# A change to a kernel

A Trainium2 kernel in raw Bass. Each change is traced through the code before it is run; then its result is given, and at the end why.

## The inputs

From the reference program:

~~~python
D_MODEL = 1024
BATCH = 1
SEQ = 256
DEPTH = 2
HEAD_DIM = 64
N_HEADS = D_MODEL // HEAD_DIM
MIX_WIDTH = N_HEADS * HEAD_DIM
N_MIXERS = 3
Q_BLOCK = 128
ROPE_THETA = 10000.0
EPS = 1e-6
NEG_INF = -1e30
BIG = 1e30
SCALE = HEAD_DIM ** -0.5
NSA_KV_HEADS = 4
NSA_CMP_LEN = 32
NSA_CMP_STRIDE = 16
NSA_SLC_LEN = 64
NSA_TOPK = 16
NSA_WINDOW = 512
NSA_Q_BLOCK = 64
A_IN = MIX_WIDTH + 6 * NSA_KV_HEADS * HEAD_DIM + 3 * N_HEADS + MIX_WIDTH
SWA_KV_HEADS = 2
SWA_WINDOW = 128
B_IN = MIX_WIDTH + 2 * SWA_KV_HEADS * HEAD_DIM + MIX_WIDTH
C_IN = 3 * MIX_WIDTH + N_HEADS + MIX_WIDTH
DEPTH_2 = 1
CHUNK = 64
N_META = 16
QBLK = 128
SB_HEADS = 8
SB_HEAD_DIM = D_MODEL // SB_HEADS
DF_HEADS = 8
DF_HEAD_DIM = D_MODEL // (2 * DF_HEADS)
SB_W = SB_HEADS * SB_HEAD_DIM
DF_QK_W = DF_HEADS * 2 * DF_HEAD_DIM
DF_V_W = DF_HEADS * 2 * DF_HEAD_DIM
IN_W = 3 * SB_W + 2 * DF_QK_W + DF_V_W
D_FF = -(-(8 * D_MODEL) // (3 * 256)) * 256
_drawn_inputs = setup_inputs
def setup_inputs(seed=0):
    out = dict(first_inputs(seed))
    for name, value in second_inputs(seed + 1).items():
        if name != "x":
            out[name + "_2"] = value
    return out
def setup_inputs(seed=0):
    import zlib
    import numpy as np
    out = dict(_drawn_inputs(seed))
    spreads = {}
    factors = {'norm_gains': 6.056,
     'a_q_gain': 8.0,
     'a_k_gain': 8.0,
     'a_cmp_pos': 3.177,
     'b_q_gain': 8.0,
     'b_k_gain': 8.0,
     'b_sinks': 64.0,
     'b_gate_2': 22.488,
     'lam_q1_2': 24.248,
     'subln_g_2': 71.064,
     'meta_2': 8.0,
     'norm_mix_g_2': 8.0,
     'w_gate_2': 4.451,
     'lam_k1_2': 7.657,
     'lam_q2_2': 8.0,
     'lam_k2_2': 8.0,
     'w_br_sb_2': 5.866,
     'norm_ffn_g_2': 8.0,
     'w_ffn_gate_2': 3.647,
     'w_ffn_up_2': 3.422,
     'w_ffn_down_2': 3.42}
    for name, (base, spread) in spreads.items():
        noise = np.random.default_rng([zlib.crc32(name.encode()), seed]).standard_normal(out[name].shape)
        drawn = base * np.exp(spread * noise) if base else spread * noise
        out[name] = jnp.asarray(drawn.astype(out[name].dtype))
    for name, factor in factors.items():
        out[name] = (out[name] * factor).astype(out[name].dtype)
    return out
~~~

## The kernel

This version passes the check below. Parts that the changes do not touch are left out, as marked.

~~~python
from contextlib import ExitStack
import numpy as np
import concourse.bass as bass
from concourse import mybir
F = mybir.dt.float32
R = mybir.dt.float32r
B16 = mybir.dt.bfloat16
I32 = mybir.dt.int32
ACT = mybir.ActivationFunctionType
ALU = mybir.AluOpType
X = mybir.AxisListType.X
P = 128
D = 1024
T = 256
KT = D // P
HD = 64
NH = 16
EPS = 1e-6
NEG = -1e30
META = 16
# ... lines 21 to 25 left out
RING = 4
SLOT = 1024
COL = (0, P + MP)
W_H = 2 * P + MP + P
KEYS = 2 * P + MP
C_ID, C_CB, C_CM, C_BM, C_IF, C_END = 0, 128, 160, 192, 200, 232
# ... lines 32 to 37 left out
    for tt in range(2):
# ... lines 39 to 56 left out
def weight_plan(w):
    chunks = []
    first = {}
    count = [0]
# ... lines 61 to 65 left out
    def tm(name, m, c0, width=512):
        v = m.rearrange("(a p) n -> p a n", p=P)
        for half in range(2):
            add(name, v[:, 4 * half:4 * half + 4, c0:c0 + width], 4, width, 2, "rows")
    def out_panels(name, m):
        v = m.rearrange("(a p) n -> p a n", p=P)
        for half in range(2):
# ... lines 73 to 79 left out
    for j, n in enumerate(("a_c", "a_s", "a_w")):
        tm(n, a, 1024 + 512 * j)
    add("a_gl", a.rearrange("(a p) n -> p a n", p=P)[:, :, 2560:2608], KT, 48, 1, "rows")
    for j in range(4):
# ... lines 84 to 91 stand in the diff
    tm("sv", c, 2048)
    tm("sv", c, 2560)
# ... lines 94 to 119 left out
def program(nc, io, out):
    chunks, first, NSUB = weight_plan(io)
# ... lines 122 to 125 left out
    with ExitStack() as ctx:
# ... lines 127 to 131 left out
        h_hi = sb("h_hi", [P, KT, W_H], R)
        h_lo = sb("h_lo", [P, KT, W_H], R)
# ... lines 134 to 140 left out
        tmp = sb("tmp", [P, 1792])
        cst = sb("cst", [P, C_END])
# ... lines 143 to 149 left out
        ps = [ctx.enter_context(nc.psum_tensor(f"bank{i}", [P, 512], F)) for i in range(8)]
        S = {}
# ... lines 152 to 166 left out
        ident = cst[:, C_ID:C_ID + P]
# ... lines 168 to 176 left out
        qr = ar[:, 0:2048].rearrange("p (t n) -> p t n", t=2)
        zs = ar[:, 2048:4096].rearrange("p (a n) -> p a n", a=8)
        kd = [ar[:, 4096 + 1024 * i:5120 + 1024 * i].rearrange("p (t g u d) -> p t g u d", t=2, g=4, u=2) for i in range(4)]
        kT = [ar[:, 8192 + 1280 * i:9472 + 1280 * i].rearrange("p (g n) -> p g n", g=5) for i in range(2)]
        kT_pos = ar[:, 8192:10752].rearrange("p (k n) -> p k n", k=2)[:, :, 1024:1280]
        vv = [ar[:, 12288 + 512 * i:12800 + 512 * i].rearrange("p (t n) -> p t n", t=2) for i in range(2)]
# ... lines 183 to 188 left out
        vblk = [ar[:, 512 * i:512 * i + 512] for i in range(2)]
        pc = ar[:, 1024:1536]
        pcT = ar[:, 1536:2048]
# ... lines 192 to 205 left out
        sm = small
        st_ss = sm[:, 744:760].rearrange("p (n t h) -> p n t h", n=4, t=2)
        st_var, st_rs = sm[:, 8:16], sm[:, 16:24]
        rp_ss, rp_va, rp_rs = sm[:, 24:32], sm[:, 32:40], sm[:, 40:48]
        gate = sm[:, 48:144].rearrange("p (t b h) -> p t b h", t=2, b=3)
        nmax = sm[:, 144:208]
        sums = sm[:, 208:272]
        facs = sm[:, 272:336]
        cmx, csum, cf0 = sm[:, 336:368], sm[:, 368:400], sm[:, 400:432]
# ... lines 215 to 219 left out
        meta_in = ar[0:META, 5120:6144]
        mt = ar[:, 7168:7296].rearrange("p (a n) -> p a n", a=KT)
        lam = sm[:, 482:490]
        hbias = sm[:, 490:506]
# ... lines 224 to 229 stand in the diff
        pos_i = sb("pos_i", [P, 2], I32)
        xg = tmp[:, 128:192].rearrange("p (g c) -> p g c", g=4)[:, :, 0:CMP]
        cmx_ps = ps[2][:, 64:144].rearrange("p (g c) -> p g c", g=5)[:, :, 0:CMP]
        xh = tmp[:, 0:64].rearrange("p (g c) -> p g c", g=4)[:, :, 0:CMP]
# ... lines 234 to 240 left out
        def q8(tt, p):
            return qr[:, tt, 512 * p:512 * p + 512].rearrange("p (h d) -> p h d", d=HD)
# ... lines 243 to 261 left out
        def bc(ap, shape, at):
            return ap.unsqueeze(at).broadcast_to(shape)
        ctx.enter_context(nc.allow_low_precision(reason="float32r halves of exact splits"))
        block = ctx.enter_context(nc.Block())
        JOBS = (
            [(qt, (a, a + 1), brs) for a in range(0, NH, 2) for qt, brs in ((1, (0,)), (1, (1,)), (0, (0, 1)))],
            [(qt, hs, (0,)) for a in range(0, NH, 4) for qt, hs in ((1, (a, a + 1)), (1, (a + 2, a + 3)), (0, (a, a + 1, a + 2, a + 3)))],
        )
        J0 = (0, len(JOBS[0]))
# ... lines 271 to 279 stand in the diff
        def pt_done(j):
            return ("pt_dve", j // 3 + 1) if j % 3 == 2 else ("pt_sb", j + 1 - (j + 1) // 3)
# ... lines 282 to 284 left out
        def _(sp):
            xd = io["x"].rearrange("b (t p) d -> p (b t) d", p=P)
            sp.dma_start(xres[:, 0, :], xd[:, 0, :]).then_inc(S["ld_x0"], 16)
            def rows(dst, src):
# ... lines 289 to 334 left out
        def _(pe):
            mm = nc.tensor.matmul
# ... lines 337 to 346 left out
            def tm_half(s, j, kt, xh_, xl_, banks, width=512, k_first=0, k_last=KT - 1, free=None):
                wh, wl = split(w_hi, s), split(w_lo, s)
                for i, (lh, ll) in enumerate(zip(xh_(kt), xl_(kt))):
# ... lines 350 to 352 left out
                    if i < 2:
                        last = three(o, lh, ll, wh[:, j, :], wl[:, j, :], kt == k_first, kt == k_last)
# ... lines 355 to 362 stand in the diff
                        last = tm_half(s, j, rows * q + j, xh_, xl_, banks, width)
                    last.then_inc(S["sub_used"], 1)
# ... lines 365 to 370 left out
            hx = lambda t: lambda kt: [t[:, kt, COL[i]:COL[i] + P] for i in range(2)]
# ... lines 372 to 383 left out
            def first_panel(n, name_s, banks, meta=None):
                x_ = [hx(h_hi), hx(h_lo)] if meta is None else [hxm(h_hi), hxm(h_lo)]
                def rows(q, i):
                    s = name_s + q
                    wh, wl = split(w_hi, s), split(w_lo, s)
                    for j in range(2):
                        kt = 2 * q + j
# ... lines 391 to 407 left out
                for q in range(4):
                    if q % 2 == 0:
                        pe.wait_ge(S["n_lo"], 4 * n + 2 + q // 2 + 1)
                    rows(q, 1).then_inc(S["sub_used"], 1)
            def head_transposes(e0, phase, srcs):
                for e, src in enumerate(srcs, e0):
                    if phase == 0 and 4 <= e < 8:
                        pe.wait_ge(S["tq_c"], e - 3)
                    elif e >= 4:
                        pe.wait_ge(S["tq_dve"], 8 + e - 3 if phase else e - 7)
                    for j, t in enumerate(src):
                        last = nc.tensor.transpose(tbank(e)[:, P * j:P * j + P], t, ident)
# ... lines 420 to 425 stand in the diff
                for f in range(a, b):
                    if f >= 2:
                        pe.wait_ge(S["z_free"], 8 * phase + f - 1)
                    fm_tile(z0 + f, hq(0), hq(1), ps[f % 2][:, 0:T])
            def attention(phase, z0):
                jobs, j0 = JOBS[phase], J0[phase]
                n = len(jobs)
                def scores(j):
# ... lines 434 to 442 stand in the diff
                    if qt:
                        if phase:
                            mm(rows[:, :, 0:P], not_after, bc(far, [P, nb, P], 1), start=False, stop=False, skip_group_check=True)
                    for k in (k_hi, k_lo):
                        for i, h in enumerate(heads):
                            last = mm(b[:, wide * i:wide * i + wide], q_st[:, h // 2, h % 2, P * qt:P * qt + P],
# ... lines 449 to 458 stand in the diff
                        pe.wait_ge(S[sem], count)
                    for i in range(4):
                        last = nc.tensor.transpose(ps[4 + j % 2][:, P * i:P * i + P], tmp[:, 512 * (j % 3) + P * i:512 * (j % 3) + P * i + P], ident)
# ... lines 462 to 476 stand in the diff
                    sem, count = pt_done(j0 + j)
# ... lines 478 to 484 stand in the diff
                            for kt in range(qt + 1):
                                for i in (i0, i0 + 1):
                                    h = heads[i]
                                    lo, c = 64 * (h % 2), T * (h // 2 % 2) + P * qt
                                    g = h // KV[phase]
# ... lines 490 to 506 stand in the diff
                        pv(j - LAG - 1)
            def out_projection(n, ready, base, step, s0, x, hi_lo):
                th, tl = hi_lo
                for q in range(4):
                    if q < 2:
                        pe.wait_ge(S[ready], base + step * (q + 1))
# ... lines 513 to 516 left out
                def rows(q, tt):
                    s = s0 + 4 + q
                    wh, wl = split(w_hi, s), split(w_lo, s)
                    for j in range(2):
                        kt = 4 + 2 * (q % 2) + j
                        last = three(ps[2 * (q // 2) + tt][:, :], x(th)(kt)[tt], x(tl)(kt)[tt], wh[:, j, :], wl[:, j, :], False, kt == KT - 1)
                    return last
                for q in range(4):
                    if q < 2:
                        pe.wait_ge(S[ready], base + step * (q + 3))
# ... lines 527 to 530 left out
                for q in range(4):
                    rows(q, 1).then_inc(S["sub_used"], 1)
# ... lines 533 to 543 left out
            pe.wait_ge(S["rp_free"], 6)
            pe.wait_ge(S["rp_act"], 6)
# ... lines 546 to 563 left out
            z_tiles(0, za, 1, 2)
            pe.wait_ge(S["rp_free"], 8)
            pe.wait_ge(S["rp_act"], 8)
# ... lines 567 to 573 stand in the diff
            pe.wait_ge(S["cm_posw"], 1)
            cm_out = [cmx_ps[64 * k:64 * k + 64] for k in range(2)]
            for l in range(16):
                for k in range(2):
# ... lines 578 to 584 stand in the diff
            pe.wait_ge(S["ld_w2"], 16)
            mm(ps[3][0:64, 0:64], hidT[0:64].rearrange("p g c -> p (g c)"), w2[0:64], start=True, stop=True)
# ... lines 587 to 592 left out
            nc.tensor.transpose(ps[3][:, 256:320], kcd, ident[0:64, 0:64]).then_inc(S["cm_ps3"], 1)
            z_tiles(0, za, 5, 6)
            pe.wait_ge(S["cm_kt"], 1)
            for qt in range(2):
                for h in range(NH):
                    last = mm(ps[4 + qt][:, 32 * h:32 * h + 32], q_st[:, h // 2, h % 2, P * qt:P * qt + P],
                              kc[:, h // 4].rearrange("p i c -> p (i c)"), start=True, stop=True)
            last.then_inc(S["cm_s"], 1)
# ... lines 601 to 621 stand in the diff
            first_panel(2, first["sv"], (0, 1, 2), "m_h")
            pe.wait_ge(S["n_lo"], 12)
            tm_panel(first["sv"] + 4, hxm(h_hi), hxm(h_lo), (4, 5, 6))
# ... lines 625 to 629 left out
            def z_scores(quad, hh):
# ... lines 631 to 636 left out
                rows = b[:, :].rearrange("p (a n) -> p a n", n=T)
                mm(rows[:, :, 0:P], not_after, bc(far, [P, 2, P], 1), start=True, stop=True)
                mm(b[:, 0:T], skT[:, h, 0:P], sqT[:, h, :], start=False, stop=True, skip_group_check=True)
                mm(b[:, T:T + P], skT[:, h, COL[1]:COL[1] + P], sqT[:, h, P:T], start=False, stop=True, skip_group_check=True).then_inc(S["zb_ps"], 1)
# ... lines 641 to 757 left out
                fm_tile(first["gate"] + f, hq(0), hq(1), ps[f % 2][:, 0:T])
# ... lines 759 to 879 left out
        def _(act):
            nxt = [0]
            A = nc.scalar.activation
            def split_hi_to(n):
                while nxt[0] < min(n, NSUB):
                    s = nxt[0]
                    c = sub_of[s][0]
                    act.wait_ge(S[f"raw{c % RAW}"], 16 * (c // RAW + 1))
                    if s >= RING:
                        act.wait_ge(S["sub_used"], s - RING + 1)
                    nc.scalar.copy(split(w_hi, s), rawsub(s)[0]).then_inc(S["hi_ready"], 1)
                    nxt[0] += 1
# ... lines 892 to 915 left out
            def head_item(done, bank, nq, v_dst, v_src, nth, free_need):
                act.wait_ge(S["sub_used"], done)
                if v_dst is not None:
                    i = nc.scalar.copy(v_dst, v_src)
                    if nq == 0:
                        i.then_inc(S["rp_act"], 1)
                        return
                    i.then_inc(S["act"], 1)
                if free_need:
                    act.wait_ge(S["rp_sum"], free_need)
                A(tmp[:, 1024:1024 + nq], ps[bank][:, 0:nq], ACT.Square).then_inc(S["rp_act"], 1)
# ... lines 927 to 934 left out
            def q_hi(e, base, tt, half):
                act.wait_ge(S["tq_ps"], base + e + 1)
                b = tbank(e)[:, :].rearrange("p (a n) -> p a n", a=4)
                for u, (lo, inc) in enumerate(((0, "act"), (64, "tq_hi"))):
                    nc.scalar.copy(q_st[lo:lo + 64, 4 * half:4 * half + 4, u, P * tt:P * tt + P], b[lo:lo + 64]).then_inc(S[inc], 1)
            def key_hi(e, base, br, tt, groups):
                act.wait_ge(S["tq_ps"], base + e + 1)
                b = tbank(e)[:, 0:P * groups].rearrange("p (a n) -> p a n", a=groups)
                nc.scalar.copy(k_hi[:, 0:groups, br, P * tt:P * tt + P], b).then_inc(S["tq_hi"], 1)
            def z_tanh(phase, z0, f):
                act.wait_ge(S["sub_used"], z0 + f + 1)
                A(zs[:, f, :], ps[f % 2][:, 0:T], ACT.Tanh, scale=0.5).then_inc(S["z_t"], 1)
            def attention(phase, z0):
# ... lines 948 to 958 stand in the diff
                        if v >= 2:
                            act.wait_ge(S["pv"], j0 + v - 1)
                        k = v % 2
                        nc.scalar.copy(xn[:, 512 * k:512 * k + 512], ps[4 + k][:, :]).then_inc(S["pt_sb"], 1)
                    if j < n:
                        qt, heads, brs = jobs[j]
                        w = P * (qt + 1)
                        act.wait_ge(S["s_max"], j0 + j + 1)
# ... lines 967 to 978 stand in the diff
                        for f in (2 * q, 2 * q + 1):
# ... lines 980 to 988 left out
            act.dma_start(cst[:, :], io["c_keep"]).then_inc(S["ld_cst"], 16)
# ... lines 990 to 1001 left out
            A(tmp[:, 0:128], tmp[:, 128:256], ACT.Sin).then_inc(S["staged"], 1)
# ... lines 1003 to 1021 left out
            A(sm[:, 48:144], sm[:, 48:144], ACT.Tanh, scale=0.5).then_inc(S["gl_t"], 1)
# ... lines 1023 to 1029 left out
            A(xg, xg, ACT.Tanh, scale=0.7978845608028654).then_inc(S["cm_t"], 1)
            for i in range(4):
                key_hi(8 + i, 0, i // 2, i % 2, 4)
# ... lines 1033 to 1059 stand in the diff
            for j in range(2):
                split_hi_to(first["sv"] + 4 * j + 4 + RING - 1)
# ... lines 1062 to 1064 left out
            for f in range(8):
                split_hi_to(first["sq"] + f + RING)
                act.wait_ge(S["sub_used"], first["sq"] + f + 1)
                A(sqT[:, f, :], ps[f % 4][:, 0:T], ACT.Copy, scale=float(P) ** -0.5).then_inc(S["fm_act"], 1)
            def z_exp(quad, hh):
# ... lines 1070 to 1073 left out
                A(l, ps[ZB[hh]][:, 0:l.shape[-1]], ACT.Abs).then_inc(S["zb_abs"], 1)
                act.wait_ge(S["zb_abs"], 2 * (5 * quad + hh) + 1)
                A(l, l, ACT.Exp, scale=-1.0).then_inc(S["zb_abs"], 1)
            def z_logs(quad):
                act.wait_ge(S["zb_abs"], 10 * quad + 10)
                for hh in range(5):
                    A(zb_log(hh), zb_log(hh), ACT.Ln, bias=1.0).then_inc(S["zb_ln"], 1)
# ... lines 1081 to 1208 left out
            for tt in range(2):
                for half in range(2):
                    act.wait_ge(S["x_new"], 13 + 2 * tt + half)
                    A(xn[:, D * tt + 512 * half:D * tt + 512 * half + 512], xres[:, tt, 512 * half:512 * half + 512], ACT.Square, scale=float(D) ** -0.5,
                      accum_out=osd[:, 44 + 2 * tt + half:45 + 2 * tt + half]).then_inc(S["fin_sq"], 1)
# ... lines 1214 to 1220 left out
        def _(dve):
# ... lines 1222 to 1224 left out
            def link(ins):
                chain[0] += 1
                ins.then_inc(S["dve"], 1)
                dve.wait_ge(S["dve"], chain[0])
            def split_lo_to(n):
                while nxt[0] < min(n, NSUB):
                    s = nxt[0]
                    dve.wait_ge(S["hi_ready"], s + 1)
                    if s >= RING:
                        dve.wait_ge(S["sub_used"], s - RING + 1)
                    V.tensor_tensor(split(w_lo, s), rawsub(s)[0], split(w_hi, s).bitcast(F), ALU.subtract).then_inc(S["lo_ready"], 1)
                    nxt[0] += 1
# ... lines 1237 to 1250 left out
            def rope_item(i, done_act, bank, heads, tab, tt, out, norm_i):
# ... lines 1252 to 1257 left out
                    V.tensor_scalar(rp_va[:, 0:heads], rp_ss[:, 0:heads], 1.0 / HD, EPS, ALU.mult, ALU.add).then_inc(S["rp_sum"], 1)
# ... lines 1259 to 1264 left out
                V.tensor_tensor(t2[:, :, 32:64], b[:, :, 0:32], bc(Sn[:, 32:64], [P, heads, 32], 1), ALU.mult).then_inc(S["rp_free"], 1)
# ... lines 1266 to 1272 left out
            def q_lo(e, base, hi_at, tt, half):
                dve.wait_ge(S["tq_hi"], hi_at + 1)
                b = tbank(e)[:, :].rearrange("p (a n) -> p a n", a=4)
                for u, (lo, to) in enumerate(((0, 64), (64, 0))):
                    dst = q_st[to:to + 64, 4 * half:4 * half + 4, u, P * tt:P * tt + P]
                    hi_ = q_st[lo:lo + 64, 4 * half:4 * half + 4, u, P * tt:P * tt + P]
                    V.tensor_tensor(dst, b[lo:lo + 64], hi_.bitcast(F), ALU.subtract).then_inc(S["tq_dve" if u else "dve"], 1)
                chain[0] += 1
            def key_lo(e, hi_at, br, tt, groups):
                dve.wait_ge(S["tq_hi"], hi_at + 1)
                b = tbank(e)[:, 0:P * groups].rearrange("p (a n) -> p a n", a=groups)
                V.tensor_tensor(k_lo[:, 0:groups, br, P * tt:P * tt + P], b, k_hi[:, 0:groups, br, P * tt:P * tt + P].bitcast(F), ALU.subtract)\
                    .then_inc(S["tq_dve"], 1)
            def meta_tokens():
                dve.wait_ge(S["m_ps"], 1)
                V.tensor_tensor(mt, ps[5][:, 0:P].rearrange("p (a n) -> p a n", a=KT), bc(gcol[:, 0:8], [P, KT, META], 2), ALU.mult).then_inc(S["m_mt"], 1)
                dve.wait_ge(S["m_mt"], 1)
                keys = [t[:, :, P:P + MP].rearrange("p a (r n) -> p a r n", n=META) for t in (h_hi, h_lo)]
                rows = h_hi[:, :, KEYS:KEYS + P].rearrange("p a (r i n) -> p a r i n", i=2, n=META)
                link(V.tensor_copy(keys[0], bc(mt, [P, KT, 2, META], 2)))
                V.tensor_tensor(keys[1], bc(mt, [P, KT, 2, META], 2), keys[0].bitcast(F), ALU.subtract).then_inc(S["m_h"], 1)
                V.tensor_copy(rows[:, :, :, 0], bc(mt, [P, KT, 4, META], 2)).then_inc(S["m_h"], 1)
                V.tensor_tensor(rows[:, :, :, 1], bc(mt, [P, KT, 4, META], 2), bc(h_hi[:, :, P:P + META].bitcast(F), [P, KT, 4, META], 2), ALU.subtract)\
                    .then_inc(S["m_h"], 1)
            def z_gate(phase, f):
                dve.wait_ge(S["z_t"], 8 * phase + f + 1)
                V.scalar_tensor_tensor(out=zs[:, f, :], in0=zs[:, f, :], scalar=1.0, in1=ps[f % 2][:, 0:T], op0=ALU.add, op1=ALU.mult)\
                    .then_inc(S["z_free"], 1)
            def attention(phase, z0):
                jobs, j0 = JOBS[phase], J0[phase]
                n = len(jobs)
                def maxima(j):
                    qt, heads, brs = jobs[j]
# ... lines 1306 to 1314 stand in the diff
                    last.then_inc(S["s_max"], 1)
                def factors(j):
                    qt, heads, brs = jobs[j]
                    nb, c = 4 // (qt + 1), VROWS * (j % 8)
                    dve.wait_ge(S["p_exp"], j0 + j + 1)
# ... lines 1320 to 1329 left out
                def take(q):
                    dve.wait_ge(S["pv"], j0 + JQ[phase] * (q + 1))
# ... lines 1332 to 1334 left out
                def low(q):
                    dve.wait_ge(S["ot_hi"], 4 * phase + q + 1)
                    for f in (2 * q, 2 * q + 1):
# ... lines 1338 to 1358 stand in the diff
                        dve.wait_ge(S["pv"], j0 + v - 1)
                        V.tensor_copy(xn[:, 512 * (v % 2):512 * (v % 2) + 512], ps[4 + v % 2][:, :]).then_inc(S["pt_dve"], 1)
                    q = quad_at(phase, j)
                    if q is not None:
                        if q == 0:
                            dve.wait_ge(S["z_free"], 8 * phase + 8)
# ... lines 1365 to 1368 left out
            def out_lo(th, tl):
                for i in range(4):
                    tt, half = i // 2, i % 2
                    dve.wait_ge(S["ot_hi"], 8 + i + 1)
                    V.tensor_tensor(tl[:, 4 * half:4 * half + 4, P * tt:P * tt + P], ps[4 + i][:, :].rearrange("p (a n) -> p a n", a=4),
                                    th[:, 4 * half:4 * half + 4, P * tt:P * tt + P].bitcast(F), ALU.subtract).then_inc(S["ot_lo"], 1)
# ... lines 1375 to 1496 left out
            V.tensor_copy(vrep, bc(hidT[64:P], [64, 4, 4, 16], 2)).then_inc(S["cm_hid"], 1)
# ... lines 1498 to 1511 left out
            V.tensor_tensor(kcd.rearrange("p (u d) -> p u d", u=2), bc(k2, [64, 2, HD], 1), bc(gb[0:64, 1, :], [64, 2, HD], 1), ALU.mult).then_inc(S["cm_k"], 1)
            z_gate(0, 4)
            split_lo_to(za + 9)
            dve.wait_ge(S["cm_ps3"], 1)
            kt_ = ps[3][:, 256:320].rearrange("p (g c) -> p g c", g=4)
# ... lines 1517 to 1560 stand in the diff
            norm_stage(2, first["b_out"])
            split_lo_to(first["sv"] + 8 + RING - 1)
# ... lines 1563 to 1806 left out
        def _(pool):
            G = nc.gpsimd
            def rstd(dst, var, wait, count, done):
                pool.wait_ge(S[wait], count)
                n = var.shape[-1]
                G.tensor_tensor(dst, var, mhalf[0:var.shape[0], 0:n], ALU.pow).then_inc(S[done], 1)
            def norm_rstd(n, tt):
                pool.wait_ge(S["n_sq"], 4 * n + 2 * tt + 2)
                c = 2 * n + tt
# ... lines 1816 to 1824 stand in the diff
                r = bc(rp_rs[:, 0:heads], [P, heads, HD], 2) if out.shape[-2] != 2 else \
                    bc(bc(rp_rs[:, 0:heads], [P, heads, 2], 2), [P, heads, 2, HD], 3)
                G.tensor_tensor(out, out, r, ALU.mult).then_inc(S["rp_out"], 1)
            def weigh(phase):
                for j, (qt, heads, brs) in enumerate(JOBS[phase]):
                    nb, c = 4 // (qt + 1), VROWS * (j % 8)
                    pool.wait_ge(S["p_fac"], J0[phase] + j + 1)
                    t = tmp[:, 512 * (j % 3):512 * (j % 3) + 512].rearrange("p (r n) -> p r n", r=nb)
                    G.tensor_tensor(t, t, bc(facs[:, c:c + nb], [P, nb, P * (qt + 1)], 2), ALU.mult).then_inc(S["p_ready"], 1)
            def load_gain(n, row, wait, count):
                pool.wait_ge(S[wait], count)
# ... lines 1836 to 1839 left out
            norm_rstd(0, 1)
            pool.wait_ge(S["ld_cst"], 16)
# ... lines 1842 to 1857 stand in the diff
            norm_rstd(2, 1)
            G.tensor_scalar(hbias, gcol[:, 8:24], 0.5, None, ALU.mult).then_inc(S["half_bias"], 1)
# ... lines 1860 to 1862 left out
            for h in range(13):
                if h < 8:
                    if h >= 2:
                        pool.wait_ge(S["d_ps"], 2 * (h - 1))
                    G.tensor_scalar(id_slope[:, h % 2, :], ident, -(2.0 ** -(h + 1)), None, ALU.mult).then_inc(S["idsl"], 1)
# ... lines 1868 to 1908 left out
~~~

## The check

Each version is built for the chip and then run in the instruction-level simulator with its race detector on. The run must end, and the outputs must be finite and agree with the reference within bounds. A version can fail by a data race, a semaphore race, a deadlock, NaN or inf, wrong values, a read of memory that it has not written, or a refusal by the build. The simulator fills memory that was never written with NaN and refuses most reads of bytes that still belong to an earlier tile.

## Change 1, to the kernel above

~~~diff
--- before.py
+++ after.py
@@ -84,8 +84,8 @@
         fm("a_z", a, 2608 + 256 * j)
     out_panels("a_out", w["a_w_out"])
     tm("b_q", b, 0)
-    tm("b_q", b, 512)
     add("b_kv", b.rearrange("(a p) n -> p a n", p=P)[:, :, 1024:1280], KT, 256, 2, "rows")
+    tm("b_q2", b, 512)
     for j in range(4):
         fm("b_z", b, 1280 + 256 * j)
     out_panels("b_out", w["b_w_out"])
@@ -224,6 +224,7 @@
         r0, r1 = sm[:, 506:522], sm[:, 522:538]
         posb = sm[:, 538:539]
         hidT = sm[:, 540:604].rearrange("p (g c) -> p g c", g=4)
+        rq = sm[:, 604:636].rearrange("p (t h) -> p t h", t=2)
         kss = sm[0:64, 668:672]
         osd = sm[:, 672:720]
         m_st = sm[0:META, 720:723]
@@ -271,9 +272,12 @@
         JQ = (6, 3)
         KV = (4, 8)
         LAG = 3
+        J4 = (4, 6)
         VROWS = 4
         def z_done(phase, j):
-            return 5 + min(j, 3) if phase == 0 else 3 + min(j, 5)
+            return 5 + min(max(j - 5, 0), 3) if phase == 0 else 3 + min(j, 5)
+        def score_bank(phase, j):
+            return ps[2 + j % 2 if j < J4[phase] else (j - J4[phase]) % 4]
         def quad_at(phase, j):
             q, r = divmod(j - JQ[phase] - LAG - 1, JQ[phase])
             return q if r == 0 and 0 <= q < 4 else None
@@ -355,8 +359,8 @@
                     else:
                         last = meta_rows(o, lh, wh[:, j, :], wl[:, j, :], kt == k_first, kt == k_last)
                 return last
-            def tm_panel(name_s, xh_, xl_, banks, width=512, rows=2):
-                for q in range(KT // rows):
+            def tm_panel(name_s, xh_, xl_, banks, width=512, rows=2, first_q=0, last_q=None):
+                for q in range(first_q, KT // rows if last_q is None else last_q):
                     s = name_s + q
                     weights_ready(s)
                     for j in range(rows):
@@ -420,6 +424,8 @@
                     last.then_inc(S["tq_ps"], 1)
             def q_tiles(tt):
                 return [[qr[:, tt, P * k:P * k + P] for k in range(4 * half, 4 * half + 4)] for half in range(2)]
+            def q_half(tt, half):
+                return [[qr[:, tt, P * k:P * k + P] for k in range(4 * half, 4 * half + 4)]]
             def k_tiles(i, groups):
                 return [[kd[i][:, tt, g].rearrange("p u d -> p (u d)") for g in range(groups)] for tt in range(2)]
             def z_tiles(phase, z0, a, b):
@@ -434,9 +440,12 @@
                     qt, heads, brs = jobs[j]
                     w = P * (qt + 1)
                     wide = w * len(brs)
-                    if j >= 2:
-                        pe.wait_ge(S["p_exp"], j0 + j - 1)
-                    b = ps[2 + j % 2]
+                    r = j - J4[phase]
+                    if r in (0, 1):
+                        pe.wait_ge(S["z_free"], 8 * phase + 7 + r)
+                    elif j >= 2:
+                        pe.wait_ge(S["p_exp"], j0 + j - 1 if r < 0 else j0 + j - 3)
+                    b = score_bank(phase, j)
                     rows = b[:, :].rearrange("p (r n) -> p r n", n=w)
                     nb = 4 // (qt + 1)
                     mm(rows[:, :, w - P:w], tri, bc(far, [P, nb, P], 1), start=True, stop=True)
@@ -449,10 +458,10 @@
                                       k[:, h // KV[phase], brs[0]:brs[-1] + 1, 0:w], start=False, stop=k is k_lo, skip_group_check=True)
                     last.then_inc(S["s_ready"], 1)
                 def transposes(j):
-                    if phase == 0 and j == 0:
-                        pe.wait_ge(S["cm_ptsb"], 1)
                     if phase and j == 1:
                         pe.wait_ge(S["m_mt"], 1)
+                    if phase == 0 and j == 3:
+                        pe.wait_ge(S["cm_ptsb"], 1)
                     pe.wait_ge(S["p_ready"], j0 + j + 1)
                     if j >= 2:
                         sem, count = pt_done(j0 + j - 2)
@@ -462,15 +471,23 @@
                     last.then_inc(S["pt_ps"], 1)
                 def compressed_weights():
                     pe.wait_ge(S["cm_p"], 1)
+                    sem, count = pt_done(1)
+                    pe.wait_ge(S[sem], count)
                     for j in range(4):
-                        last = nc.tensor.transpose(ps[4][:, P * j:P * j + P], pc[:, P * j:P * j + P], ident)
+                        last = nc.tensor.transpose(ps[5][:, P * j:P * j + P], pc[:, P * j:P * j + P], ident)
                     last.then_inc(S["cm_pt"], 1)
+                def meta_transposes():
+                    pe.wait_ge(S["m_n"], 1)
+                    for k in range(KT):
+                        last = nc.tensor.transpose(ps[5][:, META * k:META * k + META], meta_in[:, P * k:P * k + P], ident[0:META, 0:META])
+                    last.then_inc(S["m_ps"], 1)
                 def compressed_values(quad):
                     pw = pcT.rearrange("p (t h n) -> p t h n", t=2, h=2)
                     for f in (2 * quad, 2 * quad + 1):
                         half = f // 4
-                        mm(ps[6 + quad % 2][:, T * (f % 2):T * (f % 2) + T], vblk[half][:, P * (f % 4):P * (f % 4) + P], pw[:, :, half, :],
-                           start=f % 2 == 0, stop=True, skip_group_check=f % 2 == 1)
+                        last = mm(ps[6 + quad % 2][:, T * (f % 2):T * (f % 2) + T], vblk[half][:, P * (f % 4):P * (f % 4) + P], pw[:, :, half, :],
+                           start=quad > 0 and f % 2 == 0, stop=True, skip_group_check=quad == 0 or f % 2 == 1)
+                    return last
                 def pv(j):
                     qt, heads, brs = jobs[j]
                     quad = j // JQ[phase]
@@ -478,7 +495,7 @@
                     pe.wait_ge(S[sem], count)
                     if j % JQ[phase] == 0 and quad >= 2:
                         pe.wait_ge(S["og_ready"], 4 * phase + quad - 1)
-                    if phase == 0 and j % JQ[phase] == 0:
+                    if phase == 0 and quad and j % JQ[phase] == 0:
                         compressed_values(quad)
                     for i0 in range(0, len(heads), 2):
                         for br in brs:
@@ -490,17 +507,22 @@
                                     a = P * ((i * len(brs) + br - brs[0]) * (qt + 1) + kt)
                                     last = mm(ps[6 + quad % 2][lo:lo + 64, c:c + P], vv[br][:, kt, 64 * g:64 * g + 64],
                                               xn[:, 512 * (j % 2) + a:512 * (j % 2) + a + P],
-                                              start=bool(phase) and kt == 0, stop=br == (1 - phase) and kt == qt, skip_group_check=not phase)
+                                              start=kt == 0 if phase else (j == 0 and kt == 0), stop=br == (1 - phase) and kt == qt, skip_group_check=not phase)
+                    if phase == 0 and j == JQ[0] - 1:
+                        pe.wait_ge(S["cm_ptsb"], 1)
+                        last = compressed_values(0)
                     last.then_inc(S["pv"], 1)
                 for j in range(n + LAG + 1):
                     if j < n:
                         scores(j)
                     if phase and j < 5:
                         z_tiles(phase, z0, 3 + j, 4 + j)
+                    if phase and j == 0:
+                        meta_transposes()
                     if phase == 0 and j < 2:
                         z_tiles(phase, z0, 6 + j, 7 + j)
-                        if j == 1:
-                            compressed_weights()
+                    if phase == 0 and j == 5:
+                        compressed_weights()
                     if 0 <= j - LAG < n:
                         transposes(j - LAG)
                     if j > LAG:
@@ -567,7 +589,7 @@
             pe.wait_ge(S["rp_c"], 2)
             head_transposes(0, 0, k_tiles(0, 4))
             pe.wait_ge(S["rp_free"], 10)
-            pe.wait_ge(S["rp_out"], 4)
+            pe.wait_ge(S["rp_raw"], 4)
             head_transposes(2, 0, k_tiles(1, 4) + q_tiles(0) + q_tiles(1))
             pe.wait_ge(S["gates"], 1)
             pe.wait_ge(S["tq_c"], 4)
@@ -578,7 +600,7 @@
                     last = mm(cm_out[k], w1[:, k, l, :], kT[k][:, :, 2 * l:2 * l + 16 * (CMP - 1) + 1:16], start=l == 0, stop=l == 15)
             last.then_inc(S["cm_ps"], 1)
             z_tiles(0, za, 2, 3)
-            pe.wait_ge(S["rp_out"], 8)
+            pe.wait_ge(S["rp_out"], 4)
             head_transposes(8, 0, k_tiles(2, 4) + k_tiles(3, 4))
             z_tiles(0, za, 3, 4)
             pe.wait_ge(S["cm_hid"], 2)
@@ -601,21 +623,24 @@
             attention(0, za)
             out_projection(1, "ot_lo", 0, 1, first["a_out"], hx, (h_hi, h_lo))
             first_panel(1, first["b_q"], (0, 1))
-            tm_panel(first["b_q"] + 4, hx(h_hi), hx(h_lo), (2, 3))
+            tm_panel(first["b_kv"], hx(h_hi), hx(h_lo), (4, 5), width=256, rows=4)
+            tm_panel(first["b_q2"], hx(h_hi), hx(h_lo), (2, 3), last_q=3)
+            for tt in range(2):
+                pe.wait_ge(S["rp_raw"], 9 + tt)
+                head_transposes(tt, 1, q_half(tt, 0))
+            tm_panel(first["b_q2"], hx(h_hi), hx(h_lo), (2, 3), first_q=3)
             pe.wait_ge(S["rp_free"], 12)
-            tm_panel(first["b_kv"], hx(h_hi), hx(h_lo), (4, 5), width=256, rows=4)
-            z_tiles(1, first["b_z"], 0, 2)
-            pe.wait_ge(S["rp_out"], 12)
-            head_transposes(0, 1, q_tiles(0))
-            pe.wait_ge(S["rp_out"], 14)
-            head_transposes(2, 1, q_tiles(1))
+            z_tiles(1, first["b_z"], 0, 1)
+            pe.wait_ge(S["rp_free"], 14)
+            pe.wait_ge(S["rp_act"], 14)
+            pe.wait_ge(S["rp_out"], 6)
+            head_transposes(2, 1, k_tiles(2, 2))
+            z_tiles(1, first["b_z"], 1, 2)
+            for tt in range(2):
+                pe.wait_ge(S["rp_raw"], 13 + tt)
+                head_transposes(4 + tt, 1, q_half(tt, 1))
             z_tiles(1, first["b_z"], 2, 3)
-            head_transposes(4, 1, k_tiles(2, 2))
             pe.wait_ge(S["tq_dve"], 14)
-            pe.wait_ge(S["m_n"], 1)
-            for k in range(KT):
-                last = nc.tensor.transpose(ps[5][:, META * k:META * k + META], meta_in[:, P * k:P * k + P], ident[0:META, 0:META])
-            last.then_inc(S["m_ps"], 1)
             attention(1, first["b_z"])
             pe.wait_ge(S["z_free"], 16)
             out_projection(2, "ot_lo", 4, 1, first["b_out"], hx, (h_hi, h_lo))
@@ -948,11 +973,6 @@
                 jobs, j0 = JOBS[phase], J0[phase]
                 n = len(jobs)
                 for j in range(n + LAG + 2):
-                    split_hi_to(z0 + z_done(phase, j) + RING)
-                    if phase and 1 <= j <= 5:
-                        z_tanh(phase, z0, 2 + j)
-                    if phase == 0 and 1 <= j <= 2:
-                        z_tanh(phase, z0, 5 + j)
                     v = j - LAG
                     if 0 <= v < n and v % 3 != 2:
                         act.wait_ge(S["pt_ps"], j0 + v + 1)
@@ -967,12 +987,22 @@
                         if j >= 3:
                             act.wait_ge(S["pt_ps"], j0 + j - 2)
                         c = VROWS * (j % 8)
-                        b, t = ps[2 + j % 2], tmp[:, 512 * (j % 3):512 * (j % 3) + 512]
+                        b, t = score_bank(phase, j), tmp[:, 512 * (j % 3):512 * (j % 3) + 512]
                         if phase:
                             A(facs[:, 32 + c:32 + c + 4 // (qt + 1)], facs[:, 32 + c:32 + c + 4 // (qt + 1)], ACT.Exp).then_inc(S["act"], 1)
                         for i in range(4 // (qt + 1)):
-                            A(t[:, w * i:w * i + w], b[:, w * i:w * i + w], ACT.Exp, bias=nmax[:, c + i:c + i + 1], accum_out=sums[:, c + i:c + i + 1])\
+                            h = heads[i // len(brs)]
+                            A(t[:, w * i:w * i + w], b[:, w * i:w * i + w], ACT.Exp, bias=nmax[:, c + i:c + i + 1], scale=rq[:, qt, h:h + 1],
+                              accum_out=sums[:, c + i:c + i + 1])\
                                 .then_inc(S["p_exp" if i == 4 // (qt + 1) - 1 else "act"], 1)
+                    if phase == 0 and j == 1:
+                        act.wait_ge(S["cm_sub"], 1)
+                        A(pc, pc, ACT.Exp).then_inc(S["cm_exp"], 1)
+                    if phase and 1 <= j <= 5:
+                        z_tanh(phase, z0, 2 + j)
+                    if phase == 0 and 1 <= j <= 2:
+                        z_tanh(phase, z0, 5 + j)
+                    split_hi_to(z0 + z_done(phase, j) + RING)
                     q = quad_at(phase, j)
                     if q is not None:
                         act.wait_ge(S["og_ready"], 4 * phase + q + 1)
@@ -1033,27 +1063,33 @@
             for f in range(2, 6):
                 z_tanh(0, za, f)
                 split_hi_to(za + f + 5)
-            act.wait_ge(S["cm_sub"], 1)
-            A(pc, pc, ACT.Exp).then_inc(S["cm_exp"], 1)
             attention(0, za)
             norm_stage(1, first["a_out"])
-            for i in range(4):
-                split_hi_to(first["b_q"] + 4 * (i // 2) + 4 + RING - 1 + i % 2)
-                head_item(first["b_q"] + 4 * (i // 2) + 4, i, 512, None, None, 0, 8 + i)
+            base = first["b_q"] + 4
             for i in range(2):
-                split_hi_to(first["b_kv"] + 2 + RING - 1 + i)
-                head_item(first["b_kv"] + 2, 4 + i, 128, vv[0][:, i, 0:128], ps[4 + i][:, 128:256], 0, 12 + i)
+                split_hi_to(base + RING - 1 + i)
+                head_item(base, i, 512, None, None, 0, 8 + i)
+            for i in range(2):
+                split_hi_to(base + 2 + RING - 1 + i)
+                head_item(base + 2, 4 + i, 128, vv[0][:, i, 0:128], ps[4 + i][:, 128:256], 0, 10 + i)
             act.wait_ge(S["ld_meta"], 16)
             A(ar[0:META, 4096:5120], meta_in, ACT.Square, accum_out=m_st[:, 0:1]).then_inc(S["m_sq"], 1)
-            split_hi_to(first["b_z"] + 5)
-            z_tanh(1, first["b_z"], 0)
-            z_tanh(1, first["b_z"], 1)
-            for i in range(4):
-                q_hi(i, 12, i // 2, i % 2)
-            split_hi_to(first["b_z"] + 6)
-            z_tanh(1, first["b_z"], 2)
+            split_hi_to(base + 5 + RING)
             for i in range(2):
-                key_hi(4 + i, 12, 0, i, 2)
+                q_hi(i, 12, i, 0)
+            base = first["b_z"]
+            for i in range(2):
+                split_hi_to(base + RING - 1 + i)
+                head_item(base, 2 + i, 512, None, None, 0, 12 + i)
+            z_tanh(1, base, 0)
+            for i in range(2):
+                key_hi(2 + i, 12, 0, i, 2)
+            split_hi_to(base + 1 + RING)
+            z_tanh(1, base, 1)
+            for i in range(2):
+                q_hi(4 + i, 12, i, 1)
+            split_hi_to(base + 2 + RING)
+            z_tanh(1, base, 2)
             attention(1, first["b_z"])
             split_hi_to(first["b_out"] + RING)
             norm_stage(2, first["b_out"])
@@ -1306,9 +1342,12 @@
                     nb, c = 4 // (qt + 1), VROWS * (j % 8)
                     dve.wait_ge(S["s_ready"], j0 + j + 1)
                     m = nmax[:, c:c + nb]
-                    last = V.tensor_reduce(m, ps[2 + j % 2][:, :].rearrange("p (r n) -> p r n", r=nb), X, ALU.max, negate=True)
+                    last = V.tensor_reduce(m, score_bank(phase, j)[:, :].rearrange("p (r n) -> p r n", r=nb), X, ALU.max, negate=True)
+                    h = heads[0]
+                    link(last)
+                    mv = m.rearrange("p (h b) -> p h b", b=len(brs))
+                    last = V.tensor_tensor(mv, mv, bc(rq[:, qt, h:h + nb // len(brs)], [P, nb // len(brs), len(brs)], 2), ALU.mult)
                     if phase:
-                        h = heads[0]
                         link(last)
                         link(V.tensor_tensor(m, m, nsink[:, h:h + nb], ALU.min))
                         last = V.tensor_tensor(facs[:, 32 + c:32 + c + nb], m, sink[:, h:h + nb], ALU.add)
@@ -1338,21 +1377,45 @@
                         V.tensor_tensor(tok(1, f), og[:, f, :].rearrange("p (a b) -> p a b", b=P), tok(0, f).bitcast(F), ALU.subtract)\
                             .then_inc(S["ot_lo" if f % 2 else "dve"], 1)
                     chain[0] += 1
+                pcv = pc.rearrange("p (h c) -> p h c", c=16)
+                def compressed_sums():
+                    dve.wait_ge(S["cm_s"], 1)
+                    for qt in range(2):
+                        hi_s, lo_s = (ps[4 + qt][:, :].rearrange("p (h i c) -> p h i c", h=NH, i=2)[:, :, i] for i in range(2))
+                        o = pc[:, T * qt:T * qt + T].rearrange("p (h c) -> p h c", c=16)
+                        link(V.tensor_tensor(o, hi_s, bc(cst[:, C_CB + 16 * qt:C_CB + 16 * qt + 16], [P, 16, 16], 1), ALU.add))
+                        link(V.tensor_tensor(o, o, lo_s, ALU.add))
+                def compressed_shift():
+                    link(V.tensor_tensor(pcv, pcv, bc(sm[:, 604:636], [P, 32, 16], 2), ALU.mult))
+                    link(V.tensor_reduce(cmx, pcv, X, ALU.max))
+                    V.tensor_tensor(pcv, pcv, bc(cmx, [P, 32, 16], 2), ALU.subtract).then_inc(S["cm_sub"], 1)
+                def compressed_factors():
+                    dve.wait_ge(S["cm_exp"], 1)
+                    link(V.tensor_reduce(csum, pcv, X, ALU.add))
+                    link(V.reciprocal(cf0, csum))
+                    link(V.tensor_tensor(cf0.rearrange("p (t h) -> p t h", t=2), cf0.rearrange("p (t h) -> p t h", t=2), gate[:, :, 0, :], ALU.mult))
+                def compressed_weights():
+                    for qt in range(2):
+                        link(V.tensor_tensor(pc[:, T * qt:T * qt + T].rearrange("p (h c) -> p h c", c=16), pc[:, T * qt:T * qt + T].rearrange("p (h c) -> p h c", c=16),
+                                             bc(cst[:, C_CM + 16 * qt:C_CM + 16 * qt + 16], [P, 16, 16], 1), ALU.mult))
+                    V.tensor_tensor(pcv, pcv, bc(cf0, [P, 32, 16], 2), ALU.mult).then_inc(S["cm_p"], 1)
                 for j in range(n + LAG + 3):
-                    split_lo_to(z0 + z_done(phase, j) + RING)
-                    if phase and 1 <= j <= 5:
-                        z_gate(phase, 2 + j)
-                    if phase and j == 2:
-                        meta_tokens()
-                    if phase == 0 and 1 <= j <= 2:
-                        z_gate(phase, 5 + j)
-                        if j == 2:
-                            dve.wait_ge(S["cm_pt"], 1)
-                            V.tensor_copy(pcT, ps[4][:, :]).then_inc(S["cm_ptsb"], 1)
                     if j < n:
                         maxima(j)
                     if 1 <= j <= n:
                         factors(j - 1)
+                    if phase and 1 <= j <= 5:
+                        z_gate(phase, 2 + j)
+                    if phase == 0 and 1 <= j <= 2:
+                        z_gate(phase, 5 + j)
+                    if phase == 0 and j < 4:
+                        (compressed_sums, compressed_shift, compressed_factors, compressed_weights)[j]()
+                    if phase and j == 2:
+                        meta_tokens()
+                    split_lo_to(z0 + z_done(phase, j) + RING)
+                    if phase == 0 and j == 5:
+                        dve.wait_ge(S["cm_pt"], 1)
+                        V.tensor_copy(pcT, ps[5][:, :]).then_inc(S["cm_ptsb"], 1)
                     v = j - LAG
                     if 0 <= v < n and v % 3 == 2:
                         dve.wait_ge(S["pt_ps"], j0 + v + 1)
@@ -1517,44 +1580,35 @@
             link(V.tensor_copy(kc[:, :, 0], kt_))
             V.tensor_tensor(kc[:, :, 1], kt_, kc[:, :, 0].bitcast(F), ALU.subtract).then_inc(S["cm_kt"], 1)
             z_gate(0, 5)
-            dve.wait_ge(S["cm_s"], 1)
-            for qt in range(2):
-                hi_s, lo_s = (ps[4 + qt][:, :].rearrange("p (h i c) -> p h i c", h=NH, i=2)[:, :, i] for i in range(2))
-                o = pc[:, T * qt:T * qt + T].rearrange("p (h c) -> p h c", c=16)
-                link(V.tensor_tensor(o, hi_s, bc(cst[:, C_CB + 16 * qt:C_CB + 16 * qt + 16], [P, 16, 16], 1), ALU.add))
-                link(V.tensor_tensor(o, o, lo_s, ALU.add))
-            pcv = pc.rearrange("p (h c) -> p h c", c=16)
-            link(V.tensor_reduce(cmx, pcv, X, ALU.max))
-            V.tensor_tensor(pcv, pcv, bc(cmx, [P, 32, 16], 2), ALU.subtract).then_inc(S["cm_sub"], 1)
-            dve.wait_ge(S["cm_exp"], 1)
-            link(V.tensor_reduce(csum, pcv, X, ALU.add))
-            link(V.reciprocal(cf0, csum))
-            link(V.tensor_tensor(cf0.rearrange("p (t h) -> p t h", t=2), cf0.rearrange("p (t h) -> p t h", t=2), gate[:, :, 0, :], ALU.mult))
-            for qt in range(2):
-                link(V.tensor_tensor(pc[:, T * qt:T * qt + T].rearrange("p (h c) -> p h c", c=16), pc[:, T * qt:T * qt + T].rearrange("p (h c) -> p h c", c=16),
-                                     bc(cst[:, C_CM + 16 * qt:C_CM + 16 * qt + 16], [P, 16, 16], 1), ALU.mult))
-            V.tensor_tensor(pcv, pcv, bc(cf0, [P, 32, 16], 2), ALU.mult).then_inc(S["cm_p"], 1)
             attention(0, za)
             norm_stage(1, first["a_out"])
-            for i in range(4):
-                split_lo_to(first["b_q"] + 4 * (i // 2) + 4 + RING - 1 + i % 2)
-                rope_item(10 + i, 11 + i, i, 8, 4, i % 2, q8(i % 2, i // 2), 8 + i)
+            base = first["b_q"] + 4
             for i in range(2):
-                split_lo_to(first["b_kv"] + 2 + RING - 1 + i)
-                rope_item(14 + i, 15 + i, 4 + i, 2, 5, i, kd[2][:, i, 0:2], 12 + i)
+                split_lo_to(base + RING - 1 + i)
+                rope_item(10 + i, 11 + i, i, 8, 4, i, q8(i, 0), 8 + i)
+            for i in range(2):
+                split_lo_to(base + 2 + RING - 1 + i)
+                rope_item(12 + i, 13 + i, 4 + i, 2, 5, i, kd[2][:, i, 0:2], 10 + i)
             dve.wait_ge(S["m_sq"], 1)
             V.tensor_scalar(m_st[:, 1:2], m_st[:, 0:1], 1.0 / D, EPS, ALU.mult, ALU.add).then_inc(S["m_var"], 1)
-            split_lo_to(first["b_z"] + 5)
-            z_gate(1, 0)
-            z_gate(1, 1)
+            for i in range(2):
+                q_lo(i, 12, 8 + i, i, 0)
+            split_lo_to(base + 5 + RING)
+            base = first["b_z"]
             dve.wait_ge(S["m_rstd"], 1)
             V.tensor_scalar(meta_in, meta_in, m_st[:, 2:3], None, ALU.mult).then_inc(S["m_n"], 1)
-            for i in range(4):
-                q_lo(i, 12, 8 + i, i // 2, i % 2)
-            split_lo_to(first["b_z"] + 6)
+            for i in range(2):
+                split_lo_to(base + RING - 1 + i)
+                rope_item(14 + i, 15 + i, 2 + i, 8, 4, i, q8(i, 1), 12 + i)
+            z_gate(1, 0)
+            for i in range(2):
+                key_lo(2 + i, 10 + i, 0, i, 2)
+            split_lo_to(base + 1 + RING)
+            z_gate(1, 1)
+            for i in range(2):
+                q_lo(4 + i, 12, 12 + i, i, 1)
+            split_lo_to(base + 2 + RING)
             z_gate(1, 2)
-            for i in range(2):
-                key_lo(4 + i, 12 + i, 0, i, 2)
             dve.wait_ge(S["ld_misc"], 32)
             link(V.tensor_scalar(nsink, sink, -1.0, None, ALU.mult))
             attention(1, first["b_z"])
@@ -1816,9 +1870,11 @@
                 G.tensor_scalar(st_var[:, c:c + 1], st_ss[:, n, tt, 0:1], st_ss[:, n, tt, 1:2], EPS, ALU.add, ALU.add).then_inc(S["n_ss"], 1)
                 pool.wait_ge(S["n_ss"], c + 1)
                 G.tensor_tensor(st_rs[:, c:c + 1], st_var[:, c:c + 1], mhalf[:, 0:1], ALU.pow).then_inc(S["n_rstd"], 1)
-            def head_rstd(i, heads, out):
-                if i:
-                    pool.wait_ge(S["rp_out"], i)
+            def query_rstd(i, tt, half):
+                rstd(rq[:, tt, 8 * half:8 * half + 8], rp_va[:, 0:8], "rp_sum", i + 1, "rp_rstd")
+            def key_rstd(i, n, heads, out):
+                if n:
+                    pool.wait_ge(S["rp_out"], n)
                 rstd(rp_rs[:, 0:heads], rp_va[:, 0:heads], "rp_sum", i + 1, "rp_rstd")
                 pool.wait_ge(S["rp_rstd"], i + 1)
                 pool.wait_ge(S["rp_raw"], i + 1)
@@ -1842,16 +1898,22 @@
             pool.wait_ge(S["ld_stage"], 16)
             G.tensor_copy(msk[:, :], ar[:, 0:2 * P]).then_inc(S["conv"], 1)
             G.tensor_copy(crr[:, :], ar[:, G_TRI:G_END]).then_inc(S["conv"], 1)
-            for i in range(8):
-                head_rstd(i, 8 if i < 4 else 4, q8(i % 2, i // 2) if i < 4 else kd[i // 2][:, i % 2])
+            for i in range(4):
+                query_rstd(i, i % 2, i // 2)
+            for i in range(4):
+                key_rstd(4 + i, i, 4, kd[2 + i // 2][:, i % 2])
             rstd(kss[:, 2:3], kss[:, 1:2], "cm_var", 1, "cm_rstd")
             weigh(0)
             load_gain(1, io["norm_gains"][1:2, :], "pv", 24)
             norm_rstd(1, 0)
             norm_rstd(1, 1)
-            for i in range(6):
-                head_rstd(8 + i, 8 if i < 4 else 2, q8(i % 2, i // 2) if i < 4 else kd[2][:, i % 2, 0:2])
+            for i in range(2):
+                query_rstd(8 + i, i, 0)
+            for i in range(2):
+                key_rstd(10 + i, 4 + i, 2, kd[2][:, i, 0:2])
             rstd(m_st[:, 2:3], m_st[:, 1:2], "m_var", 1, "m_rstd")
+            for i in range(2):
+                query_rstd(12 + i, i, 1)
             weigh(1)
             load_gain(2, io["norm_mix_g"], "pv", 36)
             norm_rstd(2, 0)
~~~

### Trace

1. Hunks in order.
- `weight_plan`: the second b_q half becomes `b_q2`, after `b_kv`.
- New `rq = sm[:, 604:636]`.
- `J4`, `score_bank`, `z_done`: score tiles rotate over ps[2..3], then ps[0..3].
- `tm_panel` takes `first_q`/`last_q`; `q_half` is new.
- PE `scores`: waits on `z_free`/`p_exp`, new bank.
- PE `transposes`, `compressed_weights` (ps[5]), `meta_transposes` (ps[5]), `compressed_values`, `pv`: `cm_ptsb`, `cm_p`, `pt_done`, start flags in ps[6..7].
- PE loop: `compressed_weights` moves to j=5, `meta_transposes` to phase 1 j=0.
- PE projections: `rp_raw`, `rp_out`, `rp_free` waits.
- ACT attention: `split_hi_to` and `z_tanh` move behind the exps; Exp takes `scale=rq`; the exp of `pc` moves inside at j=1.
- ACT between phases: reordered head items.
- DVE `maxima`: multiplies by `rq`; DVE loop: `compressed_*` helpers at j=0..3, `z_gate` behind `factors`, `pcT` copy at j=5.
- DVE between phases: reordered.
- Pool: `query_rstd` into `rq`, `key_rstd` for keys.

2. Does `rq` overlap a neighbour? `hidT` ends at 604, `rq` ends at 636, `kss` begins at 668. `query_rstd` writes `rq[:, tt, 8*half:8*half+8]` for items 0..3: both tt, both halves, 32 columns in all. Among the printed names no overlap exists. A `[P,1]` slice as ACT `scale` is a legal per-partition pointer operand; on DVE it is a broadcast SBUF input. Names in the elided range cannot be excluded.

3. Does `score_bank` reuse a bank early in phase 0? j=0..3 use ps[2], ps[3], ps[2], ps[3], and j=2 waits `p_exp` >= 1. j=4 has r=0: ps[0], waiting `z_free` >= 7, which is the gate of z tile 6 (`ps[f % 2]` = ps[0]). j=5 takes ps[1] with `z_free` >= 8. j=6 takes ps[2] with `p_exp` >= 3, the exps of j=2. The last job, j=23, has r=19: ps[3], prior user j=19, waiting `p_exp` >= 20. Every wait names the prior user of its bank. Phase 1: j=6 is r=0 with `z_free` >= 15, tile 6 again. The banks are safe.

4. Are the accumulation flags of quad 0 right? `start=kt == 0 if phase else (j == 0 and kt == 0)`: in j=0 (qt=1, heads 0 and 1), head 0 writes partitions 0..63 and head 1 writes 64..127, so each start clears its own quadrants of ps[6]. The Trainium skill's PSUM page says a starting matmul clears bits over the bank × the quadrants written, and a later matmul overwrites where clear and adds where set. j=1 therefore adds to the same columns, j=2 overwrites columns 0..127, and j=3..5 fill heads 2 and 3. At j=5 `compressed_values(0)` runs with `start=False` over all 512 columns, whose bits are set, so it adds. For quads 1..3 the compressed matmul starts first with `start=quad > 0 and f % 2 == 0`. The sums are sound.

5. Is ps[4]/ps[5] rewritten while the compressed scores are unread? `compressed_sums` runs at DVE j=0. `transposes(0)` writes ps[4] after `p_ready` 1, which follows `p_fac` 1 from `factors(0)` at DVE j=1, after the linked sums. `compressed_weights` at PE j=5 writes ps[5] after `cm_p` and `pt_done(1)`; `transposes(3)` waits `cm_ptsb`. Ordering holds if these points are reached.

6. Are those points reached? The compressed chain is now spread over two queues, so each must be run by hand through j=0 and j=1.
Values of `z_t` at entry: the gates 0..5 are done before `attention(0, za)`, DVE ending with `z_gate(0, 5)`, and ACT with `for f in range(2, 6): z_tanh(0, za, f)`. Each `z_tanh` gives one increment, so `z_t` = 6, consistent with the gate threshold `8 * phase + f + 1` = 6 for f=5.
ACT, j=0: waits `s_max` 1, runs the exps of job 0, then `split_hi_to(za + 5 + RING)`, already done by the earlier `split_hi_to(za + f + 5)` at f=5 (za+10). No tanh at j=0.
DVE, j=0: `maxima(0)`, then `compressed_sums()` after `cm_s` 1; PE gave `cm_s` before its attention. `split_lo_to(za + 9)` is already met.
PE, j=0: `scores(0)`, tile 6 after `z_free` >= 5. PE, j=1: `scores(1)`, tile 7 after `z_free` >= 6, which the pre-attention gates supply.

7. j=1 on ACT, in printed order: the exps of job 1 (needs `s_max` 2), then
`act.wait_ge(S["cm_sub"], 1)` and `A(pc, pc, ACT.Exp)`, and only afterwards
`if phase == 0 and 1 <= j <= 2: z_tanh(phase, z0, 5 + j)`, the tanh of tile 6 which would raise `z_t` to 7.

8. j=1 on DVE, in printed order: `maxima(1)` gives `s_max` 2; `factors(0)` after `p_exp` 1; then
`if phase == 0 and 1 <= j <= 2: z_gate(phase, 5 + j)`, whose first line is `dve.wait_ge(S["z_t"], 8 * phase + f + 1)` = 7; only afterwards `(compressed_sums, compressed_shift, ...)[j]()`, where j=1 selects `compressed_shift`, whose last instruction is the one with `.then_inc(S["cm_sub"], 1)`.

9. Is there another source for either count? The old pre-attention `cm_sub` increment and the old `act.wait_ge(S["cm_sub"], 1)` before attention are removed by the diff; the only remaining increment of `cm_sub` in view is in `compressed_shift`. `z_t` rises in `z_tanh` alone in the printed code, and its exact thresholds (f + 1 per tile) leave no room for a spare count: with one, a gate would run before its tanh. Each engine follows its own instruction stream, so neither wait can be passed over: ACT holds at `cm_sub` 1 with `z_t` = 6, and DVE holds at `z_t` 7 with `cm_sub` = 0. This is a closed cycle.

10. What do the others do meanwhile? PE proceeds to `scores(2)` and `scores(3)` with `p_exp` 1 and 2, and may transpose job 0 after `p_ready` 1. At j=4, `scores(4)` waits `z_free` >= 7, needing `z_gate(0, 6)`, which never runs. Pool holds at `p_fac` 2, since `factors(1)` is at DVE j=2. Nothing breaks the cycle.

11. Remaining places, briefly. Phase 1 has no such crossing: there `z_tanh(1, 2 + j)` on ACT follows exps that, of DVE's trip j, need only `maxima(j)`, which DVE issues before `z_gate(1, 2 + j)`. `meta_tokens` at DVE j=2 waits `m_ps` from PE j=0, and `transposes(1)` waits `m_mt` before ps[5] is rewritten. The interior waits of `rope_item` are left out and cannot be checked.

12. Weighing: banks, flags and slots close for the printed lines. The crossed waits at j=1 of the first attention are unconditional and depend on no timing: ACT needs `cm_sub` before the tile-6 tanh, and DVE needs that tanh before `cm_sub`. No earlier certain fault was found. The forecast is that the run stalls in phase 0 attention and is reported as a deadlock.

Verdict before the run: it deadlocks (chance of passing: 3 in 100).

### Result

The version deadlocked.

~~~text
DeadlockException: Deadlock detected!
simulate(): machine quiescent with 76 timeline(s) still parked — deadlock:
  core 0 I-1009: parked on SemWait { wait: SyncWait { sync_type: semaphore, id: 184, ant_name: Some("z_free"), wait_mode: sem_ge_imm, wait_value: Some(7), wait_reg: None }, receive_overhead_ns: 29 }
  core 0 I-103: parked on SemWait { wait: SyncWait { sync_type: semaphore, id: 118, ant_name: Some("lo_ready"), wait_mode: sem_ge_imm, wait_value: Some(31), wait_reg: None }, receive_overhead_ns: 0 }
  core 0 I-6440: parked on SemWait { wait: SyncWait { sync_type: semaphore, id: 169, ant_name: Some("cm_sub"), wait_mode: sem_ge_imm, wait_value: S
~~~

## Trying a fix

Steps 6 to 9 found this fault. I-6440, parked on `cm_sub` (its value is cut off), fits step 7's ACT wait ahead of the tile-6 tanh; I-1009 on `z_free` 7 is step 10's `scores(4)`. `lo_ready` 31 is likely a follower. ACT should issue that tanh before waiting for `cm_sub`.

~~~diff
--- before.py
+++ after.py
@@ -996,11 +996,11 @@
                               accum_out=sums[:, c + i:c + i + 1])\
                                 .then_inc(S["p_exp" if i == 4 // (qt + 1) - 1 else "act"], 1)
-                    if phase == 0 and j == 1:
-                        act.wait_ge(S["cm_sub"], 1)
-                        A(pc, pc, ACT.Exp).then_inc(S["cm_exp"], 1)
                     if phase and 1 <= j <= 5:
                         z_tanh(phase, z0, 2 + j)
                     if phase == 0 and 1 <= j <= 2:
                         z_tanh(phase, z0, 5 + j)
+                    if phase == 0 and j == 1:
+                        act.wait_ge(S["cm_sub"], 1)
+                        A(pc, pc, ACT.Exp).then_inc(S["cm_exp"], 1)
                     split_hi_to(z0 + z_done(phase, j) + RING)
                     q = quad_at(phase, j)
~~~

The tile-6 tanh needs only the matmul that PE issues at j=0, so `z_t` reaches 7, the gate runs, and `compressed_shift` raises `cm_sub`. At j=2 `compressed_factors` then finds `cm_exp` 1. No count or space changes. The printed waits through both attentions close. The risk is a second fault that the stall hid, in left-out bank names, in the columns taken by `rq`, or in the reordered second projection. Chance of passing: 77 in 100.

The patched version passed the check.

The pass confirms that moving the tanh ahead of the `cm_sub` wait lets phase 0 run through. It cures the stall and adds no wait; nothing of the change is given up. The try's follower reading of `lo_ready` 31, marked likely, rests on left-out lines. Moving `compressed_shift` ahead of `z_gate` on DVE would be another place to mend, untested. The patched version was not run on a chip.

## Why change 1 failed

The rule is each engine's own in-order stream: the Trainium skill's overview page gives every engine its own instruction stream, and its PSUM page calls the ScalarE and VectorE queues strict FIFO. Before the change the chain up to `cm_p` stood before `attention(0, za)` on both engines, ahead of the tile-6 tanh and gate, so both queues agreed. A chip would hang too (not run there).

The trace in hindsight. Steps 6 to 9 decided it, and they hold. The result settles the question of step 9, whether another increment could free either wait: none did. Step 2 (names in the left-out range) and step 11 (the inside of `rope_item`) rest on left-out lines; the patched version's pass gives no sign of trouble there. The trace did not foresee the parked `lo_ready` wait by name.

To carry over. When a chain that passes between engines is moved within their streams, write out each engine's order of waits and increments, across loop trips too. Then check that no wait needs an increment that can come only after one standing behind that same wait on its own queue. A wait may stand ahead of an increment that another engine needs, as long as what it waits for does not depend on that increment.
